# A change to a kernel

A Trainium2 kernel in raw Bass. Each change is traced through the code before it is run; then its result is given, and at the end why.

## The inputs

From the reference program:

~~~python
D_MODEL = 1024
BATCH = 1
SEQ = 1024
DEPTH = 1
HEAD_DIM = 64
FOX_HEADS = 8
SWA_HEADS = 8
SWA_KV_HEADS = 2
SWA_GROUP = SWA_HEADS // SWA_KV_HEADS
FOX_W = FOX_HEADS * HEAD_DIM
SWA_QW = SWA_HEADS * HEAD_DIM
SWA_KVW = SWA_KV_HEADS * HEAD_DIM
MIX_WIDTH = FOX_W + SWA_QW
WINDOW = 128
Q_BLOCK = 128
ROPE_THETA = 10000.0
OFF_FQ = 0
OFF_FK = OFF_FQ + FOX_W
OFF_FV = OFF_FK + FOX_W
OFF_FF = OFF_FV + FOX_W
OFF_SQ = OFF_FF + FOX_HEADS
OFF_SK = OFF_SQ + SWA_QW
OFF_SV = OFF_SK + SWA_KVW
IN_COLS = OFF_SV + SWA_KVW
PEER_HEADS = 8
N_KEYS = 128
N_EXPERTS = N_KEYS * N_KEYS
PEER_DKEY = 256
PEER_HALF = PEER_DKEY // 2
PEER_TOPK = 16
PEER_TOK_BLOCK = 128
LN_EPS = 1e-5
ALPHA = (2.0 * DEPTH) ** 0.25
BETA = (8.0 * DEPTH) ** -0.25
kernel_name = "hymba_fox_swa_sink_peer_deepnorm"
_drawn_inputs = setup_inputs
def setup_inputs(seed: int = 0) -> dict:
    key = jax.random.key(seed)
    ks = jax.random.split(key, 14)
    f32 = jnp.float32
    nrm = lambda k, shape: jax.random.normal(k, shape, dtype=f32)
    x = nrm(ks[0], (BATCH, SEQ, D_MODEL))
    w_in = nrm(ks[1], (DEPTH, D_MODEL, IN_COLS)) * D_MODEL ** -0.5
    b_forget = 0.1 * nrm(ks[2], (DEPTH, FOX_HEADS))
    swa_sinks = 0.1 * nrm(ks[3], (DEPTH, SWA_HEADS))
    w_out = nrm(ks[4], (DEPTH, MIX_WIDTH, D_MODEL)) * MIX_WIDTH ** -0.5 * BETA
    ln1_g = 1.0 + 0.01 * nrm(ks[5], (DEPTH, D_MODEL))
    ln1_b = 0.01 * nrm(ks[6], (DEPTH, D_MODEL))
    w_query = nrm(ks[7], (DEPTH, D_MODEL, PEER_HEADS * PEER_DKEY)) * D_MODEL ** -0.5
    sub_keys = nrm(ks[8], (DEPTH, PEER_HEADS, 2, N_KEYS, PEER_HALF)) * PEER_HALF ** -0.5
    expert_u = nrm(ks[9], (DEPTH, N_EXPERTS, D_MODEL)) * D_MODEL ** -0.5
    expert_v = nrm(ks[10], (DEPTH, N_EXPERTS, D_MODEL)) * BETA
    ln2_g = 1.0 + 0.01 * nrm(ks[11], (DEPTH, D_MODEL))
    ln2_b = 0.01 * nrm(ks[12], (DEPTH, D_MODEL))
    return {"x": x, "w_in": w_in, "b_forget": b_forget, "swa_sinks": swa_sinks, "w_out": w_out,
            "ln1_g": ln1_g, "ln1_b": ln1_b, "w_query": w_query, "sub_keys": sub_keys,
            "expert_u": expert_u, "expert_v": expert_v, "ln2_g": ln2_g, "ln2_b": ln2_b}
def setup_inputs(seed=0):
    import zlib
    import numpy as np
    out = dict(_drawn_inputs(seed))
    spreads = {}
    factors = {'swa_sinks': 51.754, 'ln2_g': 32.004, 'ln2_b': 32.65}
    for name, (base, spread) in spreads.items():
        noise = np.random.default_rng([zlib.crc32(name.encode()), seed]).standard_normal(out[name].shape)
        drawn = base * np.exp(spread * noise) if base else spread * noise
        out[name] = __import__('jax').numpy.asarray(drawn.astype(out[name].dtype))
    for name, factor in factors.items():
        out[name] = (out[name] * factor).astype(out[name].dtype)
    return out
~~~

## The kernel

This version passes the check below. Parts that the changes do not touch are left out, as marked.

~~~python
from contextlib import ExitStack
from dataclasses import dataclass
import numpy as np
import concourse.bass as bass
from concourse import mybir
P = 128
D_MODEL = 1024
SEQ = 1024
KD = D_MODEL // P
TILES = SEQ // P
HEAD_DIM = 64
FOX_HEADS = 8
SWA_HEADS = 8
PAIRS = FOX_HEADS // 2
N_KEYS = 128
PEER_HEADS = 8
TOPK = 16
# ... lines 18 to 20 left out
GATHERED = 3
# ... lines 22 to 26 left out
PICKS = SHARE * GATHERED
TAKES = 2 * TURNS * PICKS
RING = 6
LN_EPS = 1e-5
ALPHA = 2.0 ** 0.25
SCALE = HEAD_DIM ** -0.5
# ... lines 33 to 41 left out
HALVES = ((0, (DENSE + 1) // 2), ((DENSE + 1) // 2, DENSE // 2))
# ... lines 43 to 63 left out
PROBS = 4
# ... lines 65 to 86 left out
def newton_rstd(dve, moments, std, rstd, tmp, moments_done, n_moments, std_done, n_std, step, n):
# ... lines 88 to 90 left out
    dve.tensor_scalar(tmp, moments[:, 1:2], LN_EPS, -0.5, ALU.add, ALU.mult).then_inc(step, 1)
    dve.wait_ge(step, n + 2)
    dve.scalar_tensor_tensor(tmp, tmp, rstd, rstd, ALU.mult, ALU.mult).then_inc(step, 1)
# ... lines 94 to 96 left out
    dve.tensor_tensor(rstd, rstd, tmp, ALU.mult).then_inc(step, 1)
    dve.wait_ge(step, n + 5)
@dataclass
class LocalAttention:
    q_t: list
    sk_t: object
    sv_rows: object
# ... lines 104 to 106 left out
def attention_phase(nc, x_t, w_fox, w_swa, w_skv, w_forget, b_forget, sinks, w_out, consts, mixed_t, neg_c_rows, wide,
                    early, x1_t, ident, iota, local):
    with ExitStack() as ctx:
        sb = lambda name, shape, dt=F32: ctx.enter_context(nc.sbuf_tensor("att_" + name, shape, dt))
        sem = lambda name: ctx.enter_context(nc.semaphore(name))
        xt = wide.rearrange("p c n -> p (c n)").bitcast(BF16).rearrange("p (h c n) -> p h c n", h=2, c=KD)
        flat = lambda at, size: early[:, at:at + size]
        w_raw = flat(0, 3 * KD * P).rearrange("p (j c n) -> p j c n", j=3, c=KD)
        at = 3 * KD * P
        w_pair = flat(at, 6 * KD * P).bitcast(BF16).rearrange("p (k h j c n) -> p k h j c n", k=2, h=2, j=3, c=KD)
        w_o_raw = [flat(at + D_MODEL * c, D_MODEL) for c in range(6)] + [flat(D_MODEL * c, D_MODEL) for c in (1, 2)]
        at += 6 * KD * P
        w_sq = flat(at, 2 * KD * P).bitcast(BF16).rearrange("p (k h c n) -> p k h c n", k=2, h=2, c=KD)
        at += 2 * KD * P
        probs = flat(at, PROBS * SEQ).rearrange("p (k n) -> p k n", k=PROBS)
        raw = flat(at + PROBS * SEQ, SEQ)
# ... lines 123 to 135 left out
        sk_t, sv_rows = local.sk_t, local.sv_rows
        rope_tmp = sb("rope_tmp", [P, SEQ])
        probs_t = sb("probs_t", [P, 2, SEQ])
        neg_max = sb("neg_max", [P, PROBS, 2])
        row_sum = sb("row_sum", [P, PROBS, 2])
# ... lines 141 to 143 left out
        w_kv_raw = probs[:, 0:2].rearrange("p j (c n) -> p j c n", c=KD)
        w_k = (probs[:, 2].bitcast(BF16).rearrange("p (h c n) -> p h c n", h=2, c=KD))
# ... lines 146 to 150 left out
        zeros = probs_t[0:FOX_HEADS, 0]
        s_psum = [ctx.enter_context(nc.psum_tensor(f"s_psum{k}", [P, 2, 512], F32)) for k in range(2)]
        t_psum = [ctx.enter_context(nc.psum_tensor(f"t_psum{k}", [P, 512], F32)) for k in range(2)]
        o_psum = ctx.enter_context(nc.psum_tensor("a_o_psum", [P, P], F32))
        p_psum = ctx.enter_context(nc.psum_tensor("p_psum", [P, 512], F32))
# ... lines 156 to 170 left out
        exp_done, turned, turn_copied = sem("exp_done"), sem("turned"), sem("turn_copied")
        inv_done, normed, pv_done = sem("inv_done"), sem("normed"), sem("pv_done")
        out_hi, out_copied = sem("out_hi"), sem("out_copied")
# ... lines 174 to 176 left out
        with nc.Block() as block:
            @block.sync
            def _(sp):
# ... lines 180 to 183 left out
                for group, (first, count) in enumerate(X_GROUPS[1:], 1):
                    for c in range(first, first + count):
# ... lines 186 to 189 left out
                sp.dma_start(ident[:, :], consts["ident"]).then_inc(const_in, 16)
# ... lines 191 to 197 left out
                def store(pair):
                    sp.wait_ge(out_copied, TILES * (pair + 1))
# ... lines 200 to 203 left out
                def swap(pair):
                    for half in range(2):
                        part = slice(half * 512, half * 512 + 512)
# ... lines 207 to 240 left out
            def _(pe):
# ... lines 242 to 245 left out
                def project_fox(pair, kp, first, last):
                    for piece in range(first, last):
# ... lines 248 to 264 left out
                def project_swa(pair, kp, first, last):
                    for piece in range(first, last):
# ... lines 267 to 299 left out
                for t in range(TILES):
                    mm = pe.transpose(s_psum[1][0:FOX_HEADS, t // 4, t % 4 * P:t % 4 * P + P], f_rows[:, t], ident)
# ... lines 302 to 305 left out
                for t in range(TILES):
                    mm = pe.transpose(t_psum[0][:, t * FOX_HEADS:(t + 1) * FOX_HEADS], c_row[:, t * P:(t + 1) * P],
                                      ident[0:FOX_HEADS, 0:FOX_HEADS])
                mm.then_inc(first_made, 1)
                def scores(pair, kp, u):
# ... lines 311 to 316 left out
                    for half in range((length + 511) // 512):
                        n = min(512, length - half * 512)
                        for hh in range(2):
                            rows = slice(HEAD_DIM * hh, HEAD_DIM * hh + HEAD_DIM)
# ... lines 321 to 326 left out
                def turn(pair, u):
                    qb, n = query_block(pair, u), UNITS * pair + u
                    pe.wait_ge(normed, n + 1)
                    if past(n):
                        pe.wait_ge(turn_copied, n)
                    for b in range(qb + 1):
                        mm = pe.transpose(t_psum[b // 4][:, b % 4 * P:b % 4 * P + P],
                                          probs[:, u % PROBS, b * P:(b + 1) * P], ident[:, :])
                    mm.then_inc(turned, 1)
                def values(pair, kp, m):
# ... lines 337 to 340 left out
                    if past(n):
                        pe.wait_ge(out_copied, n)
                    for b in range(qb + 1):
                        for hh in range(2):
                            dims = slice(HEAD_DIM * hh, HEAD_DIM * hh + HEAD_DIM)
                            mm = pe.matmul(o_psum[dims, :], v_rows[kp][:, b, dims],
                                           probs_t[:, hh, b * P:(b + 1) * P], start=(b == 0), stop=(b == qb))
                    mm.then_inc(pv_done, 1)
                def project(pair, kp, last, first, end):
                    if last:
                        for piece in range(first, end):
                            pair = piece // (2 * KD)
                            project_swa(pair, pair % 2, piece % (2 * KD), piece % (2 * KD) + 1)
                    else:
                        project_fox(pair + 1, 1 - kp, first, end)
# ... lines 356 to 378 left out
            def _(dve):
                for c in range(KD):
                    dve.wait_ge(x_hi, c + 1)
                    dve.tensor_tensor(xt[:, 1, c], x_raw[:, c], xt[:, 0, c], ALU.subtract).then_inc(x_lo, 1)
                    if c == 0:
                        dve.wait_ge(w_hi, 1)
                        dve.tensor_tensor(w_k[:, 1], w_kv_raw[:, 0], w_k[:, 0], ALU.subtract).then_inc(w_lo, 1)
                dve.wait_ge(w_hi, 3)
                dve.tensor_tensor(w_vf[:, 1, :, 0:P], w_kv_raw[:, 1], w_vf[:, 0, :, 0:P], ALU.subtract
                                  ).then_inc(w_lo, 1)
                dve.tensor_tensor(w_vf[:, 1, :, P:VF], w_f_raw[:, :, :], w_vf[:, 0, :, P:VF], ALU.subtract
                                  ).then_inc(w_lo, 1)
                dve.wait_ge(const_in, 16 * 8)
                dve.tensor_copy(ident16[:, :], ident[:, :]).then_inc(const_made, 1)
                dve.tensor_copy(masks16[:, :], masks[:, :]).then_inc(const_made, 1)
                dve.tensor_scalar(neg_sink[:, :, :], sink[:, :, :], -1.0, None, ALU.mult).then_inc(const_made, 1)
                dve.memset(zeros, 0.0).then_inc(const_made, 1)
                dve.wait_ge(first_copied, 1)
                dve.tensor_tensor(sk_t[:, :], raw[:, :], cos[:, :], ALU.mult).then_inc(rope_step, 1)
# ... lines 398 to 400 left out
                dve.tensor_scalar(f_tmp, f_flat, -1.0, None, ALU.mult).then_inc(f_step, 1)
# ... lines 402 to 405 left out
                dve.tensor_tensor(rope_tmp[:, :], s_flat[1], sin[:, :], ALU.mult).then_inc(rope_step, 1)
# ... lines 407 to 409 left out
                dve.tensor_tensor(f_flat, f_tmp, f_flat, ALU.subtract).then_inc(f_step, 1)
# ... lines 411 to 414 left out
                def copy_out(pair, kp, m):
# ... lines 416 to 419 left out
                    cols = slice(qb * P, (qb + 1) * P)
                    dve.tensor_copy(pair_out[:, kp, 0, cols], o_psum[:, :]).then_inc(out_hi, 1)
                    dve.wait_ge(out_hi, TILES * pair + m + 1)
                    dve.tensor_tensor(pair_out[:, kp, 1, cols], o_psum[:, :], pair_out[:, kp, 0, cols], ALU.subtract
                                      ).then_inc(out_copied, 1)
                def rope(pair, half):
                    n = 2 * pair + half
                    part = slice(half * 512, half * 512 + 512)
                    dve.wait_ge(chunk_copied, FOX_CHUNKS * PAIRS + SWA_CHUNKS * pair + half + 1)
                    dve.tensor_tensor(local.q_t[pair][:, part], raw[:, part], cos[:, part], ALU.mult).then_inc(rope_step, 1)
                    dve.wait_ge(shifted_in[half], 64 * (pair + 1))
                    dve.tensor_tensor(rope_tmp[:, part], rope_tmp[:, part], sin[:, part], ALU.mult).then_inc(rope_step, 1)
# ... lines 432 to 434 left out
                def bias_and_max(pair, u):
# ... lines 436 to 443 left out
                    dve.scalar_tensor_tensor(
                        probs[:, u % PROBS, 0:length],
# ... lines 446 to 449 left out
                    dve.tensor_reduce(neg_max[:, u % PROBS, 0:1], probs[:, u % PROBS, 0:length], AX.X, ALU.max,
                                      negate=True).then_inc(max_done, 1)
                def w_o_low(c):
                    dve.wait_ge(w_o_hi, c + 1)
                    dve.tensor_tensor(xt[:, 1, c], w_o_raw[c], xt[:, 0, c], ALU.subtract).then_inc(w_o_lo, 1)
                def normalise(pair, u):
                    n, length = UNITS * pair + u, (query_block(pair, u) + 1) * P
                    dve.wait_ge(exp_done, n + 1)
                    dve.reciprocal(row_sum[:, u % PROBS, 0:1], row_sum[:, u % PROBS, 0:1]).then_inc(inv_done, 1)
                    dve.wait_ge(inv_done, n + 1)
                    dve.tensor_scalar(probs[:, u % PROBS, 0:length], probs[:, u % PROBS, 0:length],
                                      row_sum[:, u % PROBS, 0:1], None, ALU.mult).then_inc(normed, 1)
                def normalise_ahead(pair, u, last):
                    if u + 1 < UNITS:
                        normalise(pair, u + 1)
                    elif not last:
                        normalise(pair + 1, 0)
# ... lines 467 to 496 left out
                normalise(0, 0)
# ... lines 498 to 500 left out
            def _(pool):
                for n in range(2 * PAIRS):
# ... lines 503 to 514 left out
                    pool.tensor_tensor(split[:, 1], raw_w, split[:, 0], ALU.subtract).then_inc(pair_lo, 1)
                pool.wait_ge(rope_step, 6 * PAIRS + 2)
                for c in range(OUT_LOW_BY_POOL):
                    pool.wait_ge(w_o_hi, c + 1)
                    pool.tensor_tensor(xt[:, 1, c], w_o_raw[c], xt[:, 0, c], ALU.subtract).then_inc(w_o_lo, 1)
            @block.scalar
            def _(act):
                def copy_chunk(pair, kp, chunk):
                    act.wait_ge(chunk_done, FOX_CHUNKS * pair + chunk + 1)
                    bank, half = chunk_bank(pair, chunk), chunk % 2
                    part = slice(half * 512, half * 512 + 512)
# ... lines 526 to 533 left out
                def copy_raw(pair, half):
# ... lines 535 to 537 left out
                    part = slice(half * 512, half * 512 + 512)
                    act.activation(raw[:, part], p_psum[:, :], ACT.Copy, scale=SCALE).then_inc(chunk_copied, 1)
                for c in range(KD):
                    for group, (first, count) in enumerate(X_GROUPS):
                        if c == first:
# ... lines 543 to 553 left out
                for k, bank in enumerate(vf_psum):
                    tiles = slice(VF_TILES * k, min(VF_TILES * (k + 1), TILES))
                    act.activation(f_rows[:, tiles], bank[:, 0:tiles.stop - tiles.start, P:VF], ACT.Copy
                                   ).then_inc(first_copied, 1)
                for k, bank in enumerate(vf_psum):
                    tiles = slice(VF_TILES * k, min(VF_TILES * (k + 1), TILES))
                    act.activation(sv_rows[:, tiles], bank[:, 0:tiles.stop - tiles.start, 0:P], ACT.Copy
# ... lines 561 to 570 left out
                def exponentials(pair, u):
                    length = (query_block(pair, u) + 1) * P
                    act.wait_ge(max_done, UNITS * pair + u + 1)
                    act.activation(probs[:, u % PROBS, 0:length], probs[:, u % PROBS, 0:length], ACT.Exp,
                                   bias=neg_max[:, u % PROBS, 0:1], accum_out=row_sum[:, u % PROBS, 0:1]
                                   ).then_inc(exp_done, 1)
                def copy_turned(pair, u):
# ... lines 578 to 582 left out
                    for bank in range((blocks + 3) // 4):
                        width = min(4, blocks - 4 * bank) * P
                        cp = act.activation(probs_t[:, u % 2, bank * 512:bank * 512 + width],
                                            t_psum[bank][:, 0:width], ACT.Copy)
# ... lines 587 to 606 left out
                    attend(pair, pair % 2, last=pair == PAIRS - 1)
def mix_phase(nc, mixed_t, x_rows, ln1_g, ln1_b, w_query, sub_keys, x1_rows, x1_split, wide, early, x1_t, ident,
              keys, local, g_psum, q_done):
    units = TILES * PAIRS
    with ExitStack() as ctx:
        sb = lambda name, shape, dt=F32: ctx.enter_context(nc.sbuf_tensor("mx_" + name, shape, dt))
        sem = lambda name: ctx.enter_context(nc.semaphore("mx_" + name))
        w_q = early.rearrange("p (s c n) -> p s c n", s=SETS, c=KD)
        w_o = wide.rearrange("p c n -> p (c n)").bitcast(BF16).rearrange("p (h c n) -> p h c n", h=2, c=KD)
        sq_t, sk_t, sv_rows = local.q_t, local.sk_t, local.sv_rows
        ident16, masks16, neg_sink = local.ident16, local.masks16, local.neg_sink
        mixed = sb("mixed", [P, 2, 2, PAIRS, P], BF16)
        near = sb("near", [P, 2, 2, PAIRS, P], BF16)
        rows = sb("rows", [P, 2, D_MODEL])
        split = sb("split", [P, 2, 2, KD, P], BF16)
# ... lines 622 to 628 stand in the diff
        std, rstd, newton = sb("std", [P, 1]), sb("rstd", [P, 1]), sb("newton", [P, 1])
        acc = [ctx.enter_context(nc.psum_tensor(f"mx_acc{k}", [P, D_MODEL], F32)) for k in range(2)]
        t_psum = ctx.enter_context(nc.psum_tensor("mx_t_psum", [P, 4 * P], F32))
        o_psum = ctx.enter_context(nc.psum_tensor("mx_o_psum", [P, 2, P], F32))
        ln_in, keys_in, sets_in = sem("ln_in"), sem("keys_in"), sem("sets_in")
        mixed_in = [sem(f"mixed_in{k}") for k in range(2)]
# ... lines 635 to 642 stand in the diff
        x1_t_ready, hi_ready, lo_ready = sem("x1_t_ready"), sem("hi_ready"), sem("lo_ready")
        x1_stored = [sem(f"x1_stored{k}") for k in range(2)]
        split_stored = [sem(f"split_stored{k}") for k in range(2)]
        def window(n):
            t = n // PAIRS
            first = P * max(t - 1, 0)
            return t, n % PAIRS, first, (t + 1) * P - first
        MIX = PAIRS // 2
        NORM, TURN, STEPS = MIX + PAIRS, MIX + 2 * PAIRS - 1, units + PAIRS + 1
        with nc.Block() as block:
            @block.sync
            def _(sp):
                def load_mixed(t):
                    sp.dma_start(mixed[:, t % 2], mixed_t[t]).then_inc(mixed_in[t % 2], 16)
                def load_rows(t):
# ... lines 658 to 681 left out
                    sp.wait_ge(x1_stored[k], 16 * (TILES // 2))
                    sp.wait_ge(split_stored[k], 16 * (TILES // 2))
                sp.wait_ge(keys_in, 16 * (TILES - 4 + 1))
            @block.tensor
            def _(pe):
                def score(n):
                    t, j, first, width = window(n)
                    if n > 0:
                        pe.wait_ge(exp_done, n)
                    for g in range(2):
                        rows_of = slice(HEAD_DIM * g, HEAD_DIM * g + HEAD_DIM)
                        pe.matmul(g_psum[:, g, 0:width], sq_t[j][rows_of, t * P:(t + 1) * P],
                                  sk_t[rows_of, first:first + width], start=True, stop=True)
                    for g in range(2):
                        mm = pe.matmul(g_psum[:, g, 0:width], ident16, masks16[:, 2 * P - width:2 * P],
# ... lines 697 to 703 stand in the diff
                        if n < PAIRS and b % 2:
                            continue
                        mm = pe.transpose(t_psum[:, b * P:(b + 1) * P], probs[:, n % 2, b * P:(b + 1) * P], ident)
                    mm.then_inc(probs_turned, 1)
# ... lines 708 to 725 stand in the diff
                        if t >= 2:
                            pe.wait_ge(hi_ready, t - 1)
                    if c >= PAIRS:
                        pe.wait_ge(out_copied, PAIRS * t + c - PAIRS + 1)
                    for a, b in ((0, 0), (0, 1), (1, 0)):
                        left = mixed[:, t % 2, a, c] if c < PAIRS else near[:, t % 2, a, c - PAIRS]
                        for half in range(2):
                            mm = pe.matmul(acc[t % 2][:, half * 512:half * 512 + 512], left,
                                           w_o[:, b, c, half * 512:half * 512 + 512],
                                           start=(c == 0 and a + b == 0), stop=(c == KD - 1 and a == 1))
                    if c == KD - 1:
                        mm.then_inc(mix_done, 1)
                def turn_x1(t):
                    pe.wait_ge(x1_done, t + 1)
                    for c in range(KD):
                        mm = pe.transpose(acc[t % 2][:, c * P:(c + 1) * P], rows[:, t % 2, c * P:(c + 1) * P], ident)
                    mm.then_inc(turned, 1)
                def first_queries(first, last):
                    pe.wait_ge(sets_in, 16 * 4)
                    pe.wait_ge(x1_t_ready, DENSE + 1)
                    for unit in range(first, last):
                        for c in range(KD):
                            mm = pe.matmul(g_psum[:, unit // 4, unit % 4 * P:unit % 4 * P + P], w_q[:, unit, c],
                                           x1_t[:, c, DENSE * P:(DENSE + 1) * P],
                                           start=(c == 0), stop=(c == KD - 1))
                        if unit % 4 == 3:
                            mm.then_inc(q_done, 1)
                score(0)
                for n in range(STEPS):
# ... lines 755 to 762 stand in the diff
                        turn_x1((n - TURN) // PAIRS)
                    if 0 <= mixed_tile < TILES:
                        mix(mixed_tile, c)
                    if n < units:
                        values(n)
                    if 0 <= mixed_tile < TILES:
                        mix(mixed_tile, c + 1)
                first_queries(0, 4)
                turn_x1(TILES - 1)
                first_queries(4, 8)
            @block.vector
# ... lines 774 to 785 stand in the diff
                    dve.wait_ge(scored, n + 1)
                    dve.tensor_reduce(neg_max[:, k], g_psum[:, :, 0:width], AX.X, ALU.max, negate=True
                                      ).then_inc(max_step, 1)
                    dve.wait_ge(max_step, n + 1)
# ... lines 790 to 808 stand in the diff
                        dve.wait_ge(rows_in[t % 2], 16 * (t // 2 + 1))
                        dve.wait_ge(mix_done, t + 1)
                        dve.scalar_tensor_tensor(row, row, ALPHA, acc[t % 2][:, :], ALU.mult, ALU.add
                                                 ).then_inc(summed, 1)
                        dve.wait_ge(summed, t + 1)
                        dve.bn_stats(stats[:, 0], row[:, 0:512])
                        dve.bn_stats(stats[:, 1], row[:, 512:1024]).then_inc(stats_done, 1)
                        dve.wait_ge(stats_done, t + 1)
                        dve.nop(nofuse=True)
                        dve.bn_aggr(moments[:, :], stats[:, :, :]).then_inc(moments_done, 1)
                    elif stage_no == 1:
                        newton_rstd(dve, moments[:, :], std[:, :], rstd[:, :], newton[:, :],
                                    moments_done, t + 1, std_done, t + 1, rstd_step, 5 * t)
                    else:
                        if t == 0:
                            dve.wait_ge(ln_in, 32)
                        dve.scalar_tensor_tensor(row, row, moments[:, 0:1], ln_g[:, :], ALU.subtract, ALU.mult
                                                 ).then_inc(centred, 1)
                        dve.wait_ge(centred, t + 1)
# ... lines 828 to 842 stand in the diff
                    width = window(n)[3]
                    act.wait_ge(probs_turned, n + 1)
                    if n > 0:
                        act.wait_ge(values_done, n)
                    act.activation(probs_t[:, :].rearrange("p (g n) -> p g n", g=2)[:, :, 0:width],
                                   t_psum[:, :].rearrange("p (g n) -> p g n", g=2)[:, :, 0:width],
                                   ACT.Copy).then_inc(turn_copied, 1)
                def exponentials(n):
                    width, k = window(n)[3], n % 2
                    act.wait_ge(gap_made, n + 1)
                    if n >= 2:
                        act.wait_ge(probs_turned, n - 1)
                    for g in range(2):
                        act.activation(probs[:, k, g * 256:g * 256 + width], g_psum[:, g, 0:width],
                                       ACT.Exp, bias=neg_max[:, k, g:g + 1], accum_out=row_sum[:, k, g:g + 1])
                    act.activation(sink_exp[:, k], sink_exp[:, k], ACT.Exp).then_inc(exp_done, 1)
# ... lines 859 to 877 left out
                for n in range(STEPS):
                    if n < units:
# ... lines 880 to 882 left out
                    if n + 1 < units:
# ... lines 884 to 888 left out
            def _(pool):
                for t in range(TILES):
                    pool.wait_ge(x1_t_ready, t + 1)
                    pool.wait_ge(hi_ready, t + 1)
                    pool.tensor_tensor(split[:, t % 2, 1], x1_t[:, :, t * P:(t + 1) * P], split[:, t % 2, 0],
                                       ALU.subtract).then_inc(lo_ready, 1)
def routing_phase(nc, gates, gates_late, pick_index, pick_gate, wide, early, x1_t, ident, iota, keys, gates_psum, q_done,
                  load_early, stage_stored, fetch_early, h_psum, xs_in, u_in, u_hi_done, u_lo_done, h_done, load_third_u,
                  u_blocks, h_early, pre_stored):
    with ExitStack() as ctx:
        sem = lambda name: ctx.enter_context(nc.semaphore(name))
        def tiles_in(scope):
            return lambda name, shape, dt=F32: scope.enter_context(nc.sbuf_tensor("rt_" + name, shape, dt))
        w_q = early.rearrange("p (s c n) -> p s c n", s=SETS, c=KD)
        t_psum = [ctx.enter_context(nc.psum_tensor(f"r_t_psum{k}", [P, 512], F32)) for k in range(2)]
        s_psum = [ctx.enter_context(nc.psum_tensor(f"r_s_psum{k}", [P, 512], F32)) for k in range(2)]
        g_psum = [gates_psum[:, k].rearrange("p (j n) -> p j n", n=N_KEYS) for k in range(2)]
        sb = tiles_in(ctx)
# ... lines 907 to 911 left out
        FEW = 4
# ... lines 913 to 926 left out
        HOTS = 2
# ... lines 928 to 938 left out
        cand_made, cand_step, pair_step, low_placed, halved, soft_step, exp_done = (
# ... lines 940 to 944 left out
        SLOTS = P // BATCH
        POOL_BOTH, POOL_LOW = (0, 1, 2, 15), (4, 5, 6, 7, 8)
# ... lines 947 to 959 left out
        def by_pair(row):
            pairs = row.rearrange("p (j two) -> p j two", two=2)
# ... lines 962 to 972 left out
        with nc.Block() as block:
# ... lines 974 to 1010 left out
            def _(pe):
# ... lines 1012 to 1030 left out
                def turn_picks(d, scored):
                    pe.wait_ge(picked_ready, d + GATHERED + 1)
                    pe.wait_ge(s_copied, scored)
                    for j in range(3):
                        mm = pe.transpose(s_psum[0][:, j * P:(j + 1) * P], picked[:, j], ident)
# ... lines 1036 to 1050 left out
                def pre(k, first, last):
                    for piece in range(first, last):
# ... lines 1053 to 1057 left out
                        t, width = HALVES[half]
                        mm = pe.matmul(h_psum[:, half, 0:width * P], u_pre[:, k % 2, c * P:(c + 1) * P],
                                       x1_t[:, c, t * P:(t + width) * P], start=(c == 0), stop=(c == KD - 1))
# ... lines 1061 to 1114 left out
            def _(act):
# ... lines 1116 to 1130 left out
                def copy_pre(k, half):
# ... lines 1132 to 1134 left out
                    t, width = HALVES[half]
                    act.activation(h_out[:, t * P:(t + width) * P], h_psum[:, half, 0:width * P], ACT.Copy
# ... lines 1137 to 1142 left out
                def softmax(t):
                    act.wait_ge(soft_step, 3 * t + 1)
                    act.activation(best[:, :, :], best[:, :, :], ACT.Exp).then_inc(exp_done, 1)
# ... lines 1146 to 1201 left out
            def _(pool):
                def products(t):
# ... lines 1204 to 1206 left out
                    for i0, i1, js in ((0, FEW, TOPK), (FEW, TOPK, FEW)):
                        at, shape = i0 * TOPK, [P, PEER_HEADS, i1 - i0, js]
                        op = pool.tensor_tensor(
                            cand[:, :, at:at + (i1 - i0) * js].rearrange("p h (i j) -> p h i j", j=js),
# ... lines 1211 to 1218 left out
                def gate_batch(d, m):
                    n, slot, first = SLOTS * d + m, m % HOTS, 0 if m in POOL_BOTH else 1
                    pool.wait_ge(high_made, n + 1)
                    pool.tensor_tensor(hot[:, slot, 2 + first:4],
                                       hot[:, slot, 0].unsqueeze(1).broadcast_to(
                                           [P, 2 - first, BATCH // 2, N_KEYS, 2]),
                                       by_pair(gates_t[:, m, first:2].rearrange("p k n -> p (k n)")).rearrange(
                                           "p (k j) n two -> p k j n two", k=2 - first), ALU.mult
                                       ).then_inc(hot_by_pool, 1)
                def step(d):
                    t = d + GATHERED
                    pool.wait_ge(picks_copied, d)
                    pool.tensor_tensor(gates_t[:, :, 1], gate_t[:, :].rearrange("p (m n) -> p m n", n=BATCH),
                                       gates_t[:, :, 0], ALU.subtract).then_inc(gate_split, 1)
# ... lines 1233 to 1254 left out
            def _(dve):
# ... lines 1256 to 1308 left out
                def find_low(t):
                    first, width = FEW * TOPK - FEW * FEW, PEER_HEADS * TOPK
                    dve.wait_ge(cand_step, 5 * t + 5)
                    dve.nop(nofuse=True)
                    dve.tensor_scalar(pair_u[:, 1], pos[:, :], float(first), float(first), ALU.max, ALU.subtract
# ... lines 1314 to 1319 left out
                    dve.tensor_tensor(best[:, :, :], best[:, :, :],
                                      gate_sum[:, :].unsqueeze(2).broadcast_to([P, PEER_HEADS, TOPK]),
                                      ALU.subtract).then_inc(soft_step, 1)
# ... lines 1323 to 1327 left out
                    dve.tensor_scalar(pair_f[:, :, :], pair_i[:, 0], -float(FEW), -float(first), ALU.mult, ALU.add
                                      ).then_inc(pair_step, 1)
                    dve.wait_ge(pair_step, 6 * t + 5)
                    dve.scalar_tensor_tensor(pair_f[:, :, :], pair_i[:, 0], -float(TOPK), pair_f[:, :, :], ALU.mult, ALU.max
# ... lines 1332 to 1341 left out
                    dve.tensor_tensor(found[:, 1], found[:, 1], top_i[:, 1].unsqueeze(2).broadcast_to(
                        [P, TOPK, TOPK, PEER_HEADS]), ALU.mult).then_inc(find_dve, 1)
                def find_high(t):
# ... lines 1345 to 1350 left out
                    dve.tensor_tensor(found[:, 0], found[:, 0], top_i[:, 0].unsqueeze(2).broadcast_to(
                        [P, TOPK, TOPK, PEER_HEADS]), ALU.mult).then_inc(find_dve, 1)
# ... lines 1353 to 1364 left out
                def sum_gates(t):
                    dve.wait_ge(exp_done, t + 1)
                    dve.tensor_reduce(gate_sum[:, :], best[:, :, :], AX.X, ALU.add).then_inc(soft_step, 1)
                def pick_gates(t):
# ... lines 1369 to 1372 left out
                    dve.tensor_tensor(picked[:, 2].rearrange("p (h k) -> p h k", k=TOPK), best[:, :, :],
                                      gate_sum[:, :].unsqueeze(2).broadcast_to([P, PEER_HEADS, TOPK]),
                                      ALU.mult).then_inc(picked_ready, 1)
# ... lines 1376 to 1394 left out
                def keep_picks(t):
                    dve.wait_ge(picked_ready, t + 1)
                    dve.scalar_tensor_tensor(pick_index[:, t], picked[:, 0], float(N_KEYS), picked[:, 1],
                                             ALU.mult, ALU.add)
                    dve.tensor_copy(pick_gate[:, t], picked[:, 2]).then_inc(kept, 1)
                    dve.wait_ge(kept, t + 1)
                def one_hots(d, m):
# ... lines 1402 to 1415 left out
                    dve.tensor_tensor(hot[:, slot, 2:2 + halves],
                                      hot[:, slot, 0].unsqueeze(1).broadcast_to([P, halves, BATCH // 2, N_KEYS, 2]),
                                      by_pair(gates_t[:, m, 0:halves].rearrange("p k n -> p (k n)")).rearrange(
                                          "p (k j) n two -> p k j n two", k=halves), ALU.mult).then_inc(hot_made, 1)
# ... lines 1420 to 1445 left out
EARLY = DENSE * 2 * KD * P // 2 + 4 * D_MODEL
# ... lines 1447 to 1449 left out
HALF = D_MODEL // 2
# ... lines 1451 to 1454 left out
def early_blocks(early):
    at = DENSE * KD * P
    return (early[:, at:at + 2 * D_MODEL].rearrange("p (k n) -> p k n", k=2),
            early[:, at + 2 * D_MODEL:at + 4 * D_MODEL].rearrange("p (k n) -> p k n", k=V_RING))
# ... lines 1459 to 1462 left out
def early_rows(early):
    at = EARLY + 2 * KD * P
    return [early[:, at + r * D_MODEL:at + (r + 1) * D_MODEL] for r in range(EARLY_ROWS)]
# ... lines 1466 to 1469 left out
def split_u_low(dve, u_raw, u_split, arrived, hi_done, lo_done, b):
    dve.wait_ge(arrived[b % 2], 16 * (b // 2 + 1))
    dve.wait_ge(hi_done, b + 1)
    dve.tensor_tensor(u_split[:, b % 2, 1], u_raw[:, b % 2].rearrange("p (c n) -> p c n", c=KD),
                      u_split[:, b % 2, 0], ALU.subtract).then_inc(lo_done, 1)
def u_products(pe, bank, u_split, xs, k, c, halves):
    for part in range(2):
        for xpart in range(2 - part):
            for half in halves:
                first, width = HALVES[half]
                mm = pe.matmul(bank(half)[:, 0:width * P], u_split[:, k, part, c],
                               xs[:, first:first + width, xpart, c, :],
                               start=(c == 0 and part == 0 and xpart == 0), stop=(c == KD - 1 and part == 1))
    return mm
def fetch_row(pool, row, source, pick_index, tile, at, arrived):
    pool.indirect_dma_start(row, None, source, bass.IndirectOffsetOnAxis(ap=pick_index[:, tile, at:at + 1], axis=0)
# ... lines 1486 to 1491 left out
def expert_phase(nc, u_blocks, v_blocks, u_rows, v_rows, gates, gates_late, ln2_g, ln2_b, out,
# ... lines 1493 to 1514 left out
    with ExitStack() as ctx:
        sb = lambda name, shape, dt: ctx.enter_context(nc.sbuf_tensor(name, shape, dt))
        sem = lambda name: ctx.enter_context(nc.semaphore(name))
# ... lines 1518 to 1538 left out
        o_psum = [g_psum[:, k] for k in range(2)] + [
            ctx.enter_context(nc.psum_tensor(f"o_psum{t}", [P, HALF], F32))[:, :] for t in range(2, DENSE)]
        h_spare = ctx.enter_context(nc.psum_tensor("h_spare", [P, 512], F32))
# ... lines 1542 to 1551 left out
        scaled, rows_done, out_stored = sem("scaled2"), sem("rows_done2"), sem("out_stored")
# ... lines 1553 to 1557 left out
        with nc.Block() as block:
            @block.sync
            def _(sp):
# ... lines 1561 to 1575 left out
                def refill(i, r=0, first=False, end=False):
                    for q in range(SPAN):
# ... lines 1578 to 1589 left out
                        if first and q % 2 == 1 and q // 2 < DENSE:
                            load_rows_of_x1(sp, GATHERED + q // 2, GATHERED + q // 2 + 1)
                        if first and q == 2 * DENSE + 1:
                            sp.dma_start(ln_g[:, :], ln2_g.partition_broadcast(P)).then_inc(ln_in, 16)
                        if first and q == 2 * DENSE + 3:
# ... lines 1595 to 1615 left out
                for i in range(PERIODS):
                    refill(i, first=i == 0, end=i == LAST)
# ... lines 1618 to 1622 left out
            def _(act):
# ... lines 1624 to 1626 left out
                def gelu(b):
# ... lines 1628 to 1635 left out
                    for half, (first, width) in enumerate(HALVES if b in UP_INDEX else ()):
                        op = act.activation(act_out[:, b % 2, first * P:(first + width) * P],
                                            h_bank(b, half)[:, 0:width * P], ACT.Gelu)
# ... lines 1639 to 1708 left out
            def _(dve):
                dve.memset(eps[:, :], LN_EPS).then_inc(eps_set, 1)
                def gate_block(b):
# ... lines 1712 to 1716 left out
                    dve.tensor_tensor(rows, rows, gate[:, g % 2, :, q, :], ALU.mult).then_inc(gated, 1)
                def split_w_lo(b):
                    slot = w_slot(b // SPAN, b % SPAN)
                    dve.wait_ge(w_hi_done, b + 1)
                    dve.tensor_tensor(w_split[:, slot, 1], act_out[:, b % 2], w_split[:, slot, 0], ALU.subtract
# ... lines 1722 to 1725 left out
                def split_v_lo(m):
# ... lines 1727 to 1729 left out
                    dve.tensor_tensor(v_split[:, k, 1], v_raw[:, k], v_split[:, k, 0], ALU.subtract
                                      ).then_inc(v_lo_done, 1)
                def add(n, t):
# ... lines 1733 to 1741 left out
                    row = acc[:, GATHERED + t, half * HALF:(half + 1) * HALF]
                    dve.scalar_tensor_tensor(row, row, ALPHA if n < 2 else 1.0, o_psum[t], ALU.mult, ALU.add
                                             ).then_inc(o_added, 1)
                def take(n):
                    tile, i, k, row = n % GATHERED, n // PICKS, n % PICKS // GATHERED, fetched[n % RING]
                    dve.wait_ge(fetched_in[n % RING], 16 * (n // RING + 1))
                    if n < TAKES // 2:
                        dve.tensor_tensor_reduce(row, row, acc[:, tile], 1.0, 0.0,
                                                 ALU.mult, ALU.add, dots[:, k, tile:tile + 1]).then_inc(row_used, 1)
                    else:
                        dve.wait_ge(row_used, n - GATHERED + 1)
                        dve.scalar_tensor_tensor(acc[:, tile], row, dots[:, k, tile:tile + 1], acc[:, tile],
                                                 ALU.mult, ALU.add).then_inc(row_used, 1)
# ... lines 1755 to 1779 left out
                def scale_gathered():
                    dve.wait_ge(row_used, TAKES // 2)
                    for tile in range(GATHERED):
                        dve.tensor_scalar(acc[:, tile], acc[:, tile], ALPHA, None, ALU.mult).then_inc(weigh_step, 1)
                def weigh():
                    dve.wait_ge(dots_gelu, 1)
                    dve.tensor_tensor(dots_all[:, :, :], dots_all[:, :, :], pick_gate[:, :, :], ALU.mult
# ... lines 1787 to 1817 left out
                def scale_rows(t):
                    dve.wait_ge(mean_made, t + 1)
                    dve.scalar_tensor_tensor(acc[:, t], acc[:, t], neg_mean[:, t:t + 1], ln_g[:, :], ALU.add, ALU.mult
                                             ).then_inc(scaled, 1)
                def root(t):
# ... lines 1823 to 1825 left out
                    dve.tensor_scalar(tmp, squares[:, t:t + 1], -0.5 / D_MODEL, -0.5 * LN_EPS, ALU.mult, ALU.add
                                      ).then_inc(rstd_step, 1)
                    dve.wait_ge(rstd_step, 4 * t + 2)
                    dve.scalar_tensor_tensor(tmp, tmp, r, r, ALU.mult, ALU.mult).then_inc(rstd_step, 1)
                    dve.wait_ge(rstd_step, 4 * t + 3)
                    dve.scalar_tensor_tensor(r, tmp, 1.5, r, ALU.add, ALU.mult).then_inc(rstd_step, 1)
                def finish(t):
                    dve.wait_ge(scaled, t + 1)
                    dve.wait_ge(rstd_step, 4 * t + 4)
                    dve.scalar_tensor_tensor(acc[:, t], acc[:, t], rstd[:, t:t + 1], ln_b[:, :], ALU.mult, ALU.add
# ... lines 1836 to 1864 left out
            def _(pe):
# ... lines 1866 to 1879 left out
                def block_of_tile(r, half, q, t):
                    k = (SPAN * half + q) % V_RING
                    for part, vpart in ((0, 0), (0, 1), (1, 0)):
                        mm = pe.matmul(o_psum[t], w_split[:, w_slot(r, q), part, t * P:(t + 1) * P],
# ... lines 1884 to 1919 left out
def shape_constants():
    token = np.arange(SEQ, dtype=np.float32)
    half = HEAD_DIM // 2
# ... lines 1923 to 1925 left out
    for d in range(P):
        rot[d + half if d % HEAD_DIM < half else d - half, d] = 1.0
    q, k = np.arange(P)[:, None], np.arange(P)[None, :]
    masks = np.concatenate([np.where(k > q, 0.0, LOW), np.where(k <= q, 0.0, LOW)], 1).astype(np.float32)
    return {
        "ident": np.eye(P, dtype=np.float32),
        "rot": rot,
        "cos": np.tile(np.cos(angle).astype(np.float32), (P // half, 1)),
        "sin": np.tile(np.sin(angle).astype(np.float32), (P // half, 1)) * np.where(
            np.arange(P) % HEAD_DIM < half, -1, 1).astype(np.float32)[:, None],
# ... lines 1936 to 1940 left out
def laid_out(x, w_in, b_forget, swa_sinks, w_out, ln1_g, ln1_b, w_query, sub_keys, expert_u, expert_v,
             ln2_g, ln2_b):
    fox = FOX_HEADS * HEAD_DIM
    w, x = w_in[0], x[0]
    swa = 3 * fox + FOX_HEADS
    skv = swa + SWA_HEADS * HEAD_DIM
    beside = (np.arange(SWA_HEADS * HEAD_DIM).reshape(2, PAIRS, HEAD_DIM).transpose(1, 0, 2)).ravel()
# ... lines 1948 to 1970 left out
def build(nc, dram, out):
# ... lines 1972 to 1979 left out
    with ExitStack() as ctx:
        sb = lambda name, shape, dt=F32: ctx.enter_context(nc.sbuf_tensor(name, shape, dt))
        sem = lambda name: ctx.enter_context(nc.semaphore(name))
# ... lines 1983 to 2003 left out
        def fetch_early(pool):
            for n, row in enumerate(early_rows(early)):
                fetch_row(pool, row, dram["u_rows"], pick_index, n % GATHERED, n // GATHERED, fetched_in[n])
        def load_rows_of_x1(sp, first, last):
            for t in range(first, last):
                sp.dma_start(wide[:, t], x1_rows[(DENSE + t) % TILES]
                             ).then_inc(acc_in if t < GATHERED else dense_in, 16)
        with ExitStack() as routing, ExitStack() as attention:
            rt = lambda name, shape, dt=F32: routing.enter_context(nc.sbuf_tensor(name, shape, dt))
            at = lambda name, shape, dt=F32: attention.enter_context(nc.sbuf_tensor(name, shape, dt))
            x1_t, keys = rt("x1_t", [P, KD, SEQ])[:, :, :], rt("keys", [P, SETS, N_KEYS])[:, :, :]
            ident, iota = rt("ident_sb", [P, P])[:, :], rt("iota_sb", [P, N_KEYS])[:, :]
            q_done = routing.enter_context(nc.semaphore("q_done"))
            local = LocalAttention(
                q_t=[at(f"sq_t{j}", [P, SEQ])[:, :] for j in range(PAIRS)], sk_t=at("sk_t", [P, SEQ])[:, :],
                sv_rows=at("sv_rows", [P, TILES, P])[:, :, :], ident16=at("ident16", [P, P], BF16)[:, :],
                masks16=at("masks16", [P, 2 * P], BF16)[:, :], neg_sink=at("neg_sink", [P, PAIRS, 2])[:, :, :])
            attention_phase(nc, dram["x_t"], dram["w_fox"], dram["w_swa"], dram["w_skv"], dram["w_forget"],
                            dram["b_forget"], dram["sinks"], dram["w_out"], dram, mixed_t, neg_c_rows, wide, early,
                            x1_t, ident, iota, local)
            g_psum = ctx.enter_context(nc.psum_tensor("g_psum", [P, 2, 512], F32))
            mix_phase(nc, mixed_t, dram["x_rows"], dram["ln1_g"], dram["ln1_b"], dram["w_query"],
                      dram["sub_keys"], x1_rows, x1_split, wide, early, x1_t, ident, keys, local, g_psum, q_done)
            attention.close()
            h_psum = ctx.enter_context(nc.psum_tensor("h_psum", [P, 2, 512], F32))
            routing_phase(nc, gates, gates_late, pick_index, pick_gate, wide, early, x1_t, ident, iota, keys, g_psum, q_done,
# ... lines 2030 to 2046 left out
~~~

## The check

Each version is built for the chip and then run in the instruction-level simulator with its race detector on. The run must end, and the outputs must be finite and agree with the reference within bounds. A version can fail by a data race, a semaphore race, a deadlock, NaN or inf, wrong values, a read of memory that it has not written, or a refusal by the build. The simulator fills memory that was never written with NaN and refuses most reads of bytes that still belong to an earlier tile. The race detector takes semaphore waits and drains, with what follows from them, as order. Queue order serves between TensorE's matmuls and transposes, except in the row-tile case below; on another engine it does not order a compute instruction's write after an earlier compute instruction's read, whatever the distance. It also counts as data races, when nothing orders them, two engines on one PSUM bank and 32-partition quadrant, reads included; two matmuls from different row tiles of one tiling mode into one bank and quadrant; and two Pool instructions in which different Q7 cores both read or both write the same 16 partitions, the cores being counted from each operand's start partition. A wait on an engine's compute instruction covers its earlier compute instructions. Most reads of SBUF or PSUM bytes last written under another tensor's name are refused, padding included.

## Change 1, to the kernel above

~~~diff
--- before.py
+++ after.py
@@ -622,7 +622,6 @@
         ln_g, ln_b = sb("ln_g", [P, D_MODEL]), sb("ln_b", [P, D_MODEL])
         probs = sb("probs", [P, 2, 4 * P])
         probs_t = sb("probs_t", [P, 4 * P])
-        o_rows = sb("o_rows", [P, P])
         neg_max, row_sum, sink_exp = sb("neg_max", [P, 2, 2]), sb("row_sum", [P, 2, 2]), sb("sink_exp", [P, 2, 2])
         eps = sb("eps", [P, 1])
         stats, moments = sb("stats", [P, 2, 6]), sb("moments", [P, 2])
@@ -635,8 +634,8 @@
         rows_in = [sem(f"rows_in{k}") for k in range(2)]
         scored, max_step, neg_max_made, gap_made = sem("scored"), sem("max_step"), sem("neg_max_made"), sem("gap_made")
         exp_done, probs_turned, turn_copied = sem("exp_done"), sem("probs_turned"), sem("turn_copied")
-        sum_step, inv_made, values_done, out_scaled = sem("sum_step"), sem("inv_made"), sem("values_done"), sem("out_scaled")
-        out_turned, out_high, out_copied = sem("out_turned"), sem("out_high"), sem("out_copied")
+        sum_step, inv_made, normed, values_done = sem("sum_step"), sem("inv_made"), sem("normed"), sem("values_done")
+        out_high, out_copied = sem("out_high"), sem("out_copied")
         eps_set, mix_done, summed, stats_done = sem("eps_set"), sem("mix_done"), sem("summed"), sem("stats_done")
         moments_done, std_done, rstd_step = sem("moments_done"), sem("std_done"), sem("rstd_step")
         centred, x1_done, turned = sem("centred"), sem("x1_done"), sem("turned")
@@ -697,7 +696,7 @@
                                        start=False, stop=True, skip_group_check=True)
                     mm.then_inc(scored, 1)
                 def turn_probs(n):
-                    pe.wait_ge(exp_done, n + 1)
+                    pe.wait_ge(normed, n + 1)
                     if n > 0:
                         pe.wait_ge(turn_copied, n)
                     for b in range(4):
@@ -708,18 +707,14 @@
                 def values(n):
                     t, j, first, width = window(n)
                     pe.wait_ge(turn_copied, n + 1)
-                    if n > 0:
-                        pe.wait_ge(out_copied, n)
-                    for g in range(2):
-                        cols = slice(HEAD_DIM * g, HEAD_DIM * g + HEAD_DIM)
-                        for b in range(width // P):
-                            at = (2 * g + b) * P
-                            mm = pe.matmul(o_psum[:, 0, cols], probs_t[:, at:at + P],
-                                           sv_rows[:, first // P + b, cols], start=(b == 0), stop=(b == width // P - 1))
+                    if n > 1:
+                        pe.wait_ge(out_copied, n - 1)
+                    for b in range(width // P):
+                        for g in range(2):
+                            dims, at = slice(HEAD_DIM * g, HEAD_DIM * g + HEAD_DIM), (2 * g + b) * P
+                            mm = pe.matmul(o_psum[dims, n % 2], sv_rows[:, first // P + b, dims],
+                                           probs_t[:, at:at + P], start=(b == 0), stop=(b == width // P - 1))
                     mm.then_inc(values_done, 1)
-                def turn_out(n):
-                    pe.wait_ge(out_scaled, n + 1)
-                    pe.transpose(o_psum[:, 1], o_rows[:, :], ident).then_inc(out_turned, 1)
                 def mix(t, c):
                     if c == 0:
                         pe.wait_ge(mixed_in[t % 2], 16 * (t // 2 + 1))
@@ -755,8 +750,6 @@
                     mixed_tile, c = (n - MIX) // PAIRS, 2 * ((n - MIX) % PAIRS)
                     if n < units:
                         turn_probs(n)
-                    if 0 < n <= units:
-                        turn_out(n - 1)
                     if n + 1 < units:
                         score(n + 1)
                     if n >= TURN and (n - TURN) % PAIRS == 0 and (n - TURN) // PAIRS < TILES - 1:
@@ -774,12 +767,12 @@
             def _(dve):
                 def copy_out(n):
                     t, j = n // PAIRS, n % PAIRS
-                    dve.wait_ge(out_turned, n + 1)
+                    dve.wait_ge(values_done, n + 1)
                     if j == 0 and t >= 2:
                         dve.wait_ge(mix_done, t - 1)
-                    dve.tensor_copy(near[:, t % 2, 0, j], o_psum[:, 1]).then_inc(out_high, 1)
+                    dve.tensor_copy(near[:, t % 2, 0, j], o_psum[:, n % 2]).then_inc(out_high, 1)
                     dve.wait_ge(out_high, n + 1)
-                    dve.tensor_tensor(near[:, t % 2, 1, j], o_psum[:, 1], near[:, t % 2, 0, j], ALU.subtract
+                    dve.tensor_tensor(near[:, t % 2, 1, j], o_psum[:, n % 2], near[:, t % 2, 0, j], ALU.subtract
                                       ).then_inc(out_copied, 1)
                 def maxima(n):
                     (t, j, _, width), k = window(n), n % 2
@@ -790,19 +783,17 @@
                     dve.tensor_tensor(neg_max[:, k], neg_max[:, k], neg_sink[:, j], ALU.min).then_inc(neg_max_made, 1)
                     dve.wait_ge(neg_max_made, n + 1)
                     dve.tensor_tensor(sink_exp[:, k], neg_max[:, k], neg_sink[:, j], ALU.subtract).then_inc(gap_made, 1)
-                def scale_out(n):
-                    k = n % 2
+                def normalise(n):
+                    k, width = n % 2, window(n)[3]
                     dve.wait_ge(exp_done, n + 1)
                     dve.tensor_tensor(row_sum[:, k], row_sum[:, k], sink_exp[:, k], ALU.add).then_inc(sum_step, 1)
                     dve.wait_ge(sum_step, n + 1)
                     dve.reciprocal(row_sum[:, k], row_sum[:, k]).then_inc(inv_made, 1)
-                    dve.wait_ge(values_done, n + 1)
                     dve.wait_ge(inv_made, n + 1)
                     for g in range(2):
-                        cols = slice(HEAD_DIM * g, HEAD_DIM * g + HEAD_DIM)
-                        scaled = dve.tensor_scalar(o_rows[:, cols], o_psum[:, 0, cols], row_sum[:, k, g:g + 1], None,
-                                                   ALU.mult)
-                    scaled.then_inc(out_scaled, 1)
+                        row = probs[:, k, g * 256:g * 256 + width]
+                        scaled = dve.tensor_scalar(row, row, row_sum[:, k, g:g + 1], None, ALU.mult)
+                    scaled.then_inc(normed, 1)
                 def norm(t, stage_no):
                     row = rows[:, t % 2]
                     if stage_no == 0:
@@ -828,15 +819,16 @@
                         dve.scalar_tensor_tensor(row, row, rstd[:, :], ln_b[:, :], ALU.mult, ALU.add).then_inc(x1_done, 1)
                 dve.memset(eps[:, :], LN_EPS).then_inc(eps_set, 1)
                 maxima(0)
+                normalise(0)
                 for n in range(STEPS):
                     if 0 < n <= units:
                         copy_out(n - 1)
                     if n + 1 < units:
                         maxima(n + 1)
-                    if n < units:
-                        scale_out(n)
                     if n >= NORM and (n - NORM) % PAIRS < 3:
                         norm((n - NORM) // PAIRS, (n - NORM) % PAIRS)
+                    if n + 1 < units:
+                        normalise(n + 1)
             @block.scalar
             def _(act):
                 def copy_turned(n):
~~~

### Trace

1. The hunks in order.
- Hunk 1 removes the SBUF tensor `o_rows`.
- Hunk 2 drops `out_scaled` and `out_turned` and adds `normed`.
- Hunk 3: `turn_probs` waits on `normed` instead of `exp_done`.
- Hunk 4: `values` swaps its operands, writes `o_psum[dims, n % 2]`, loops `b` outside `g`, and waits `out_copied >= n - 1`; `turn_out` goes.
- Hunk 5 removes the `turn_out` call.
- Hunk 6: `copy_out` waits on `values_done` and reads `o_psum[:, n % 2]`.
- Hunk 7: `scale_out` becomes `normalise`, scaling `probs` in place and incrementing `normed`.
- Hunk 8 calls `normalise(0)` before the loop and `normalise(n + 1)` at the end of each trip.

2. Constants. PAIRS = 4, TILES = 8, units = 32, MIX = 2, NORM = 6, TURN = 9, STEPS = 37. `width` is 128 for n < 4 and 256 after. `o_psum` is `[P, 2, P]` fp32: 2 × 128 × 4 = 1024 bytes per partition. `acc` takes 2 × 2 banks, `t_psum` 1, `g_psum` 2, which leaves one bank of eight for `o_psum`. Both slots `n % 2` therefore lie in the same 2 KiB bank.

3. Operands of the new matmul. The stationary operand `sv_rows[:, first // P + b, dims]` is 128 × 64, the moving operand `probs_t[:, at:at + P]` is 128 × 128, the output `o_psum[dims, n % 2]` is 64 partitions × 128 columns starting at partition 0 or 64. `attention_phase` has the form `pe.matmul(o_psum[dims, :], v_rows[kp][:, b, dims], probs_t[...])`, and the contraction spans all 128 rows, so no second row tile is involved. The output holds dims on partitions and queries on columns, the layout that `turn_out` produced. The operands are legal.

4. Do the interleaved groups clear each other's bits? At b = 0, g = 0 starts on quadrants 0-1 and g = 1 starts on quadrants 2-3. The Trainium skill, "PSUM — Partial Sum Buffer", states that a first matmul clears the bank's bits only on the quadrants it writes and leaves the data alone. So g = 1 does not disturb g = 0, and the finished result in the other slot keeps its bytes. The accumulation is sound.

5. `normalise` on `probs`. It waits `exp_done >= n + 1`, which the last activation of `exponentials(n)` increments and which covers the two earlier ones. It then waits `inv_made >= n + 1` before using `row_sum`. The two `tensor_scalar` rows are disjoint, `0:width` and `256:256 + width`. For n < 4, `turn_probs` skips odd `b`, so it reads blocks 0 and 2, exactly those scaled. `turn_probs(n)` waits `normed >= n + 1`, one increment per unit, n = 0..31. The slot is next written by `exponentials(n + 2)`, behind `probs_turned >= n + 1`, which follows `normed`. That wait also orders the next `accum_out` into `row_sum[:, k]`.

6. `sink_exp[:, k]` is read in `normalise(n)` and rewritten in `maxima(n + 2)`. Between them VectorE waits `sum_step >= n + 1`, incremented by the reading instruction itself. The write is ordered.

7. Waits that left with `turn_out` and `scale_out`. In the passing code `values(n)` waited `out_copied >= n`, so `copy_out(n - 1)` had left the bank. `turn_out(n)` waited `out_scaled`, so the reads of slot 0 had ended. TensorE and VectorE alternated on the one bank. Now only `pe.wait_ge(out_copied, n - 1)` for n > 1 remains, which names `copy_out(n - 2)`, the reader of the same slot.

8. Is `copy_out(n - 1)`, reading slot `(n - 1) % 2`, ordered against `values(n)`, writing slot `n % 2`? TensorE trip n runs `turn_probs(n)`, `score(n + 1)`, perhaps `turn_x1`, `mix`, `values(n)`, `mix`. VectorE runs `maxima(0)`, `normalise(0)`; trip 0: `maxima(1)`, `normalise(1)`; trip 1: `copy_out(0)`, `maxima(2)`, `normalise(2)`.
- n = 1: `values(1)` has no `out_copied` wait. It waits `turn_copied >= 2`, which follows `probs_turned >= 2`, `normed >= 2`, that is `normalise(1)`, issued before `copy_out(0)`. `copy_turned(1)` also waits `values_done >= 1`, a TensorE event.
- `score(2)` waits `exp_done >= 2`, from `exponentials(1)`, behind `gap_made >= 2`, from `maxima(1)`; also before `copy_out(0)`.
- `mix` does not run on trip 1: `(1 - 2) // 4 = -1`.

No TensorE wait up to `values(1)` reaches `copy_out(0)`.

9. A path through ScalarE? `copy_turned(1)` would follow `copy_out(0)` only if an earlier ScalarE instruction waited on VectorE's trip 1. `exponentials(2)` waits `gap_made >= 3`, from `maxima(2)`, which comes after `copy_out(0)`, and a wait on an engine's compute instruction covers its earlier compute instructions. The calls in the ScalarE loop are left out (lines 880 to 888); the printed guards are `if n < units:` first and `if n + 1 < units:` second. If `exponentials(2)` stood before `copy_turned(1)` on that queue the pair would be ordered. It waits only `probs_turned >= 1` and `gap_made >= 3`, so no wait forbids that order, but no printed guard has the form `n + 2 < units`, and `exponentials(32)` would need `score(32)`, which is never issued. The printed lines give no such ordering.

10. The other direction. Of TensorE's increments `copy_out(0)` waits for `values_done >= 1` only, so it does not follow `values(1)`. Both are released by `values(0)`: VectorE starts two reads of the bank over all 128 partitions, while ScalarE runs `copy_turned(1)` and TensorE then writes quadrants 0-3 of the same bank. The same PSUM page states that two engines on one bank and quadrant collide even at different columns, and the check counts that as a data race.

11. Later trips. On trip n, `mix(mixed_tile, c)` waits `out_copied >= 4t + c - 3` for c ≥ 4. At n = 4 (t = 0, c = 4) it waits 1 before `values(4)`, which would need 4. At n = 5 (c = 6) it waits 3, where 5 is needed. At n = 31, `(29 // 4, 2 × 1)` gives c = 2 and no wait; `values(31)` waits 30 where 31 is needed. The gap stays open through the last unit.

12. Deadlock? `normalise(n + 1)` needs `exponentials(n + 1)`, which needs `maxima(n + 1)`, earlier in the same trip, and `probs_turned >= n`, from the previous TensorE trip. `maxima(n + 1)` needs `score(n + 1)`, behind `turn_probs(n)`, whose `normed >= n + 1` came from VectorE trip n - 1. `copy_out(n - 1)` needs `values(n - 1)`. The second `mix` at n = 5 (c = 7) waits `out_copied >= 4`, from `copy_out(3)` on VectorE trip 4. `norm` at n = 6 waits `mix_done >= 1`, from TensorE trip 5. Every wait points backwards.

13. `near` and space. The `mix_done` wait in `copy_out` is unchanged, and `out_high` still orders the low part. SBUF use shrinks by `o_rows`. Each new semaphore has one incrementing engine.

14. Weighing. Operands, accumulation, counts and values hold, and no cycle appears. The one fault is structural: `values(n)` and `copy_out(n - 1)` touch the single bank of `o_psum` with no wait between them, first at n = 1 and on every schedule as far as the detector's ordering goes. The unprinted ScalarE loop is the only place that could close it. The forecast is a PSUM bank conflict reported as a data race.

Verdict before the run: it fails with a data race (chance of passing: 6 in 100).

### Result

The version failed with a data race.

~~~text
PsumBankConflict: PSUM bank conflict (core 0): PE WRITE(mx_o_psum) and the earlier DVE READ(mx_o_psum) both use PSUM bank 7, partitions 0-31, and nothing orders them: the earlier instruction is DVE instruction #389 and engine PE is only synchronized with DVE instructions through #387.
Prior Instruction I-5335 : DVE TensorTensor wait:S[mx_out_high]>=1 out=[dt.bfloat16@mx_near_set+512:[[2048, 128], [1, 128]]] in=[dt.float32@mx_o_psum_set:[[256, 128], [1, 128]], dt.bfloat16@mx_near_set:[[2048, 128], [1, 128]]] op=AluOpType.subtract  update:S[mx_out_copied]++1
Current Instruction I-4234 :  PE Matmult wait:S[mx_turn_copied]>=2 out=[dt.float32@mx_o_psum_set+128:[[256, 64], [1, 128]]] in=[dt.float32@mx_probs_t_set:[[512, 128], [1, 128]], dt.float32@sv_rows_set:[[1024, 128], [1, 64]]] start_tensor_calc=True stop_tensor_calc=True tile_size=(128, 64) tile_position=(0, 0) 
~~~

## Trying a fix

Step 8 found it: I-5335, awaiting `mx_out_high` >= 1, is `copy_out(0)`'s subtract, DVE #389. I-4234, awaiting `mx_turn_copied` >= 2, is `values(1)`, synchronized only through #387. `values(n)` must wait for `out_copied >= n`.

~~~diff
--- before.py
+++ after.py
@@ -708,6 +708,6 @@
                     t, j, first, width = window(n)
                     pe.wait_ge(turn_copied, n + 1)
-                    if n > 1:
-                        pe.wait_ge(out_copied, n - 1)
+                    if n > 0:
+                        pe.wait_ge(out_copied, n)
                     for b in range(width // P):
                         for g in range(2):
~~~

The wait puts both reads in `copy_out(n - 1)` before `values(n)` writes bank 7, whichever slot is used. No cycle shows: `copy_out(n - 1)` opens VectorE trip n and needs `values(n - 1)` and an older `mix_done`, while `normalise(n)` is already issued. The count reaches n after n copies. The main risk is a second fault behind unit 1, likely through the left-out ScalarE calls now that `norm` precedes `normalise(n + 1)`; the printed orders support passing. Chance of passing: 90 in 100.

The patched version passed the check.

The run confirms that `if n > 0: pe.wait_ge(out_copied, n)` removes the conflict and that no second fault or deadlock stood behind it in the check; the patched version was not run on a chip. It cures the fault. Given up is the overlap of `values(n)` with `copy_out(n - 1)`, so the second slot, though still indexed, buys none there. The operand swap and `normalise` remain.

## Why change 1 failed

The rule comes from the check and from the Trainium skill, "PSUM — Partial Sum Buffer": two engines on one bank and quadrant collide even at disjoint columns. In the passing kernel `pe.wait_ge(out_copied, n)` and `pe.wait_ge(out_scaled, n + 1)`, with VectorE's waits on `out_turned` and `values_done`, kept the engines alternating. On a chip (not run) an overlap would, by that page, raise a collision error and mostly give colliding readers wrong data.

The trace in hindsight. Steps 8 and 10 decided it, on the bank arithmetic of step 2.

Step 11's numbers hold on a recount: `mix` waits for 1 before `values(4)`, which needs 4, and for 3 before `values(5)`, which needs 5. The wait in `values(n)` itself stops at `n - 1`, one short each time.

Step 9 rested on left-out ScalarE lines; the first result settles that no path through `exponentials(2)` orders `copy_out(0)` before `values(1)`. Step 12 likewise assumed the unprinted ScalarE order; the patched version, with a stricter wait, ran to the end.

To carry over. When a change double-buffers a PSUM tensor by slot index and loosens the wait to the reader of the same slot, add up the bytes per partition: where two engines use slots within one 2 KiB bank and quadrant, a wait must order the writer of one slot and the reader of the other, in one direction or the other.
